# A change to a kernel

A Trainium2 kernel in raw Bass. Each change is traced through the code before it is run; then its result is given, and at the end why.

## The inputs

From the reference program:

~~~python
D_MODEL = 1024
BATCH = 1
SEQ = 128
DEPTH = 2
DEC_BATCH = 1
DEC_SEQ = 512
PAST_LEN = 128
GRID_W = 64
N_MIXERS = 2
N_DA = (DEPTH + 1) // 2
N_ML = DEPTH // 2
DA_HEADS = 8
DA_DK = 64
DA_DV = 2 * DA_DK
DA_QK = DA_HEADS * 2 * DA_DK
DA_V = DA_HEADS * DA_DV
ML_HEADS = 4
ML_DK = D_MODEL // 2 // ML_HEADS
ML_DV = D_MODEL // ML_HEADS
ML_QK = ML_HEADS * ML_DK
ML_V = ML_HEADS * ML_DV
ML_GATES = 2 * 2 * ML_HEADS
ML_IN = 2 * ML_QK + 2 * ML_V + ML_GATES
ML_CHUNK = 64
CONV_W = 3
D_FF = 2816
Q_BLOCK = 128
ROPE_THETA = 10000.0
ALPHA = (2 * DEPTH) ** 0.25
BETA = (8 * DEPTH) ** -0.25
EPS = 1e-5
kernel_name = 'hybrid_diffattn_mlstm_dit_step'
~~~

The reference program's inputs, by name, type and shape:

~~~text
x_prompt: float32 [1, 128, 1024]
x_sample: float32 [1, 512, 1024]
c: float32 [1, 1024]
cache_k: float32 [1, 1, 128, 8, 2, 64]
cache_v: float32 [1, 1, 128, 8, 128]
state_C: float32 [1, 1, 2, 4, 128, 256]
state_n: float32 [1, 1, 2, 4, 128]
state_m: float32 [1, 1, 2, 4]
c_ctx: float32 [1024]
ada_w: float32 [2, 1024, 6144]
ada_b: float32 [2, 6144]
ln_g: float32 [2, 2, 1024]
ln_b: float32 [2, 2, 1024]
da_w_qkv: float32 [1, 1024, 3072]
da_lam: float32 [1, 4, 64]
da_subln: float32 [1, 128]
da_w_o: float32 [1, 1024, 1024]
ml_w_in: float32 [1, 1024, 3088]
ml_conv_w: float32 [1, 3, 1024]
ml_conv_b: float32 [1, 1024]
ml_b_gate: float32 [1, 16]
ml_norm_w: float32 [1, 4, 256]
ml_w_out: float32 [1, 1024, 1024]
ffn_w_up: float32 [2, 1024, 5632]
ffn_conv_w: float32 [2, 3, 5632]
ffn_conv_b: float32 [2, 5632]
ffn_w_down: float32 [2, 2816, 1024]
~~~

## The kernel

This version passes the check below. Parts that the changes do not touch are left out, as marked.

~~~python
import math
from contextlib import ExitStack
import numpy as np
import concourse.bass as bass
from concourse import mybir
F32 = mybir.dt.float32
F32R = mybir.dt.float32r
ALU = mybir.AluOpType
ACT = mybir.ActivationFunctionType
AX = mybir.AxisListType
P = 128
D = 1024
KT = D // P
# ... lines 14 to 19 left out
GH = DFF // P // 2
# ... lines 21 to 24 left out
DEPTH = 2
ALPHA = (2 * DEPTH) ** 0.25
EPS = 1e-5
LAM_INIT = 0.8 - 0.6 * math.exp(-0.3 * 0)
QSCALE = DK ** -0.5
KSCALE = MDK ** -0.5
NMOD = 6 * KT
NB = 10
# ... lines 33 to 39 stand in the diff
V_FCW = V_LNB + DEPTH * 2 * KT
V_FCB = V_FCW + DEPTH * 2 * 3 * 2 * GH
V_MCW = V_FCB + DEPTH * 2 * 2 * GH
V_MCB = V_MCW + 3 * KT
V_SUB = V_MCB + KT
# ... lines 45 to 50 left out
NV = V_COND + 2 * KT
# ... lines 52 to 108 left out
ML_ORDER = [at for _, at in sorted((_ml_unit(what, h), 6 * h + c) for h in range(ML_HEADS)
                                   for c, what in enumerate(("q", "k", "v0", "v1", "o0", "o1")))]
GCOL = ((0, 4), (32, 12), (64, 0), (96, 8))
def hybrid_step(nc, a, o):
    ctx = ExitStack()
    with ctx:
        def sb(name, shape, dt=F32, scope=ctx):
            return scope.enter_context(nc.sbuf_tensor(name, shape, dt))
        def ps(name, shape, scope=ctx):
            return scope.enter_context(nc.psum_tensor(name, shape, F32))
        def sem(name):
            return ctx.enter_context(nc.semaphore(name))
# ... lines 121 to 126 left out
        vec = sb("vec", [P, NV])
        ident = sb("ident", [P, P])
        ones = sb("ones", [P, P])
        mean_w = sb("mean_w", [P, P])
        cond = sb("cond", [P, KT, 2])
        mods = sb("mods", [P, DEPTH * NMOD, 2])
# ... lines 133 to 135 left out
        xb = sb("xb", [P, KT])
        nst = sb("nst", [P, 2, ML_HEADS])
        mst = sb("mst", [P, 1])
        sx = sb("sx", [P, TP + 2])
        ss = sb("ss", [P, TP])
# ... lines 141 to 147 stand in the diff
            fus = [sb(f"fus{k}", [P, TP + 2], F32, s) for k in range(2)]
            fcv = [sb(f"fcv{k}", [P, TP], F32, s) for k in range(2)]
            fsg = sb("fsg", [P, TP], F32, s)
            fpr = sb("fpr", [P, TP], F32, s)
            sqj = [sb(f"sqj{k}", [P, TP], F32, s) for k in range(2)]
            with ExitStack() as g:
# ... lines 154 to 165 stand in the diff
            Qh = [sb(f"Qh{k}", [P, TP], F32R, s) for k in range(2)]
            Ql = [sb(f"Ql{k}", [P, TP], F32R, s) for k in range(2)]
            KW = TP - 2 + PAST
            Kh = [sb(f"Kh{k}", [P, KW], F32R, s) for k in range(2)]
            Kl = [sb(f"Kl{k}", [P, KW], F32R, s) for k in range(2)]
# ... lines 171 to 221 left out
        pj = [ps(f"pj{k}", [P, 2, 512]) for k in range(1)]
        with ExitStack() as s:
            pj.append(ps("pj1", [P, 2, 512], s))
            st_mu = ps("st_mu", [P, 2, 512], s)
# ... lines 226 to 238 stand in the diff
            psO = ps("psO", [P, 512], s)
        with ExitStack() as s:
            mS = ps("mS", [P, 2, 512], s)
            mT = ps("mT", [P, 2, 512], s)
            mO = ps("mO", [P, 2, 512], s)
        vec_in, const_in, perm_in, rope_in, ckv_in = (
            sem(n) for n in ("vec_in", "const_in", "perm_in", "rope_in", "ckv_in"))
        w_landed = [sem(f"w_landed{k}") for k in range(2)]
        w_hi, w_lo = sem("w_hi"), sem("w_lo")
        tile_done = sem("tile_done")
        pj_copied = sem("pj_copied")
        pj_added = sem("pj_added")
        aw_landed = [sem(f"aw_landed{k}") for k in range(AS)]
        xin = [sem(f"xin{j}") for j in range(KT)]
        fw_landed = [sem(f"fw_landed{k}") for k in range(FS)]
        fw_used, frow_copied, frow_turned = sem("fw_used"), sem("frow_copied"), sem("frow_turned")
        mods_ready = sem("mods_ready")
        mur_ready, side_ready = sem("mur_ready"), sem("side_ready")
# ... lines 257 to 263 stand in the diff
            sem(n) for n in ("sx_ready", "mu_done", "musq_ready", "sq_ready", "ss_ready", "va_done", "var_ready", "rstd_ready",
                             "rstd_psum", "xn_ready"))
        conv_ready, silu_ready, prod_ready, g_hi, g_ready = (
            sem(n) for n in ("conv_ready", "silu_ready", "prod_ready", "g_hi", "g_ready"))
        out_done, y_ready = sem("out_done"), sem("y_ready")
        lam_prod, lam_exp = sem("lam_prod"), sem("lam_exp")
        sc_done, nmax_ready, exp_ready, att_ready = (sem(n) for n in ("sc_done", "nmax_ready", "exp_ready", "att_ready"))
        t_full, t_free = sem("t_full"), sem("t_free")
        at_hi = sem("at_hi")
        roped, qk_hi, qk_ready, v_hi = (sem(n) for n in ("roped", "qk_hi", "qk_ready", "v_hi"))
        kv_out = [sem("k_out"), sem("v_out")]
        ck_split, sc_part = sem("ck_split"), sem("sc_part")
        ckc_hi = sem("ckc_hi")
        o_full, o_free, osq_ready, onorm, rms_ready = (
            sem(n) for n in ("o_full", "o_free", "osq_ready", "onorm", "rms_ready"))
        (wg_in, wg_clear, tri_in, wgh_ready, wg_ready, g_done, g_copied, ax_ready, ln_ready, lf_ready, a_ready, gm_ready, gx_ready,
         gq_ready, ab_ready, mt_full, mt_free, ms_done, ma_ready, mk_ready, me_ready, mat_hi, mo_full, mo_free,
         msq_ready, mrstd, mconv, msilu, mq_hi, ml_split, mc_hi, c0_in, c0_split, mv_full, mv_hi, mv_lo, c_out, mout_done, sig_ready) = (
            sem(n) for n in (
# ... lines 283 to 286 left out
        block = ctx.enter_context(nc.Block())
        def U(v):
            return v // 2, v % 2
        def loop(eng, n, body):
            with eng.Fori(0, n) as i:
                body(i)
        @block.sync
        def _(sp):
            sp.dma_start(vec[:, :], a["vecs"]).then_inc(vec_in, 16)
            sp.dma_start(ident[:, :], a["mats"][:, 0]).then_inc(const_in, 16)
# ... lines 297 to 300 left out
            def load_ada(units):
                for u in units:
                    if u >= AS:
                        sp.wait_ge(aw_used, u - AS + 1)
                    sp.dma_start(awr[u % AS][:, :, :].rearrange("p a n -> p (a n)"), a["w_ada"][u]).then_inc(aw_landed[u % AS], 16)
            def load_block(n, first=False):
                for k in range(FS):
                    if not first:
                        sp.wait_ge(fw_used, 4 * n + k - 3)
                    sp.dma_start(fwr[k][:, :, :].rearrange("p a n -> p (a n)"), a["w_ada"][bass.ds(4 * NB + 4 * n + k, 1)].rearrange(
                        "a p n -> p (a n)")).then_inc(fw_landed[k], 16)
            def load_qkv(v):
                load(a["w_qkv"][v], v // 2, v % 2, D, first=v < 2)
            def load_run(w, base, n, width, at=0):
                def body(i):
                    load_pair(w, base, i, width, at)
                loop(sp, n // 2, body)
            def load_pair(w, base, i, width, at):
                for k in range(2):
                    load(w[bass.ds(2 * i + k + at, 1)].rearrange("a p n -> p (a n)"), base // 2 + i, k, width)
# ... lines 321 to 334 left out
            load_ada(range(39, 4 * NB))
            load_qkv(5)
            load_run(a["w_qkv"], 6, 3 * DA_HEADS - 6, D, at=6)
            load_run(a["w_wo"], U_WO, KT, D)
            def load_ffn(layer, base):
                for half in range(2):
                    b = base + half * (2 * GH + KT)
                    at = (2 * layer + half) * 2 * GH
                    if layer:
                        load_run(a["w_up"], b, 2 * GH, D, at=at)
                    else:
                        for i in range(3):
                            load_pair(a["w_up"], b, i, D, at)
                        if half == 0:
                            sp.wait_ge(tile_done, b + 3)
                        load_block(7 * half, first=half == 0)
                        with sp.Fori(3, 9) as i:
                            load_pair(a["w_up"], b, i, D, at)
                            load_block(i + (7 * half - 2))
                        for i in range(9, GH):
                            load_pair(a["w_up"], b, i, D, at)
                    load_run(a["w_dn"], b + 2 * GH, KT, WMAX, at=(2 * layer + half) * KT)
# ... lines 357 to 359 left out
            for v, at in enumerate(ML_ORDER):
                load(a["w_mlin"][at], (U_MLIN + v) // 2, v % 2, D)
# ... lines 362 to 373 left out
        @block.gpsimd
        def _(pool):
            nc.gpsimd.memset(ones[:, :], 1.0)
            nc.gpsimd.memset(mean_w[:, :], 1.0 / D).then_inc(ones_ready, 1)
            def split_run(base, n, width):
                def body(i):
                    for k in range(2):
                        pool.wait_ge(w_hi, base + 2 * i + k + 1)
                        nc.gpsimd.tensor_tensor(wlo[k][:, 0:width], wraw[k][:, 0:width],
                                                whi[k][:, 0:width].bitcast(F32), ALU.subtract).then_inc(w_lo, 1)
                loop(pool, n // 2, body)
            def split_ffn(base, n, first):
                b = base + 2 * GH + KT
                for j in range(KT):
                    if j == 0:
                        pool.wait_ge(w_hi, base + first + 1)
                        nc.gpsimd.tensor_tensor(wnl[:, :], wraw[0][:, 0:D], wnh[:, :].bitcast(F32), ALU.subtract).then_inc(w_lo, 1)
                    else:
                        split_one(base + first + j, D)
                    residual(j)
                split_run(base + first + KT, 2 * GH - first - KT, D)
                split_run(base + 2 * GH, KT, WMAX)
                split_run(b, 2 * GH, D)
                out_split(b + 2 * GH, n, WMAX, 0)
            def output_lo(src, h_inst):
                def body(j):
                    pool.wait_ge(h_hi, KT * h_inst + j + 1)
                    lo, x, hi = (t[:, bass.ds(j, 1), :].rearrange("p a t -> p (a t)") for t in (Hl, src, Hh))
                    nc.gpsimd.tensor_tensor(lo, x, hi.bitcast(F32), ALU.subtract).then_inc(o_ready, 1)
                loop(pool, KT, body)
            def out_split(base, n, width, first):
                for i in range(first, KT):
                    k = i % 2
                    pool.wait_ge(w_hi, base + i + 1)
# ... lines 408 to 413 left out
            def add_square(n, j):
                pool.wait_ge(sq_ready, KT * n + j + 1)
                if j == 1:
                    if n:
                        pool.wait_ge(va_done, n)
                    nc.gpsimd.tensor_tensor(ss[:, :], sqj[0][:, :], sqj[1][:, :], ALU.add).then_inc(ss_ready, 1)
                else:
                    pool.wait_ge(ss_ready, ADDS * n + j - 1)
                    nc.gpsimd.tensor_tensor(ss[:, :], ss[:, :], sqj[j % 2][:, :], ALU.add).then_inc(ss_ready, 1)
# ... lines 423 to 426 left out
            def residual(j):
                nc.gpsimd.tensor_scalar(X[:, j, :], X[:, j, :], xa[:, j:j + 1], xb[:, j:j + 1], ALU.mult,
                                        ALU.add).then_inc(x_ready, 1)
# ... lines 430 to 463 left out
        @block.tensor
        def _(pe):
            mm = nc.tensor.matmul
            def tile(pair, k, ks, n_k=KT, src=None, pairs=1, read=None, spare=None):
# ... lines 468 to 476 left out
                for j in ks:
                    wh, wl = (w[:, j * P:(j + 1) * P] for w in spare or (whi[k], wlo[k]))
                    for n, (w, x) in enumerate(((wh, hi), (wh, lo), (wl, hi))):
                        for c in range(2):
                            last = mm(out[:, c, 0:HALF], w, x[:, j, c * HALF:(c + 1) * HALF],
                                      start=(j == 0 and n == 0), stop=(j == n_k - 1 and n == 2))
                if ks[-1] == n_k - 1:
                    last.then_inc(tile_done, 1)
            FULL = range(KT)
            def first_pair(pair, n_k, ready, base, src=None, reads=((), ())):
                for j in range(n_k):
# ... lines 488 to 520 stand in the diff
                if n:
                    pe.wait_ge(rstd_psum, n)
                for c in range(2):
                    mm(st_mu[:, c, 0:HALF], mean_w[:, :], sx[:, c * HALF:(c + 1) * HALF], start=True, stop=False)
                pe.wait_ge(ss_ready, ADDS * (n + 1))
                for c in range(2):
                    mm(st_va[:, c, 0:HALF], mean_w[:, :], ss[:, c * HALF:(c + 1) * HALF], start=True, stop=False)
                pe.wait_ge(pj_added, 2 + KT * (RUNS[n] + 1))
                for c in range(2):
                    last = mm(st_mu[:, c, 0:HALF], mean_w[:, :], X[:, LAST, c * HALF:(c + 1) * HALF], start=False, stop=True)
                last.then_inc(mu_done, 1)
                pe.wait_ge(sq_ready, KT * (n + 1))
                for c in range(2):
                    last = mm(st_va[:, c, 0:HALF], mean_w[:, :], sqj[LAST % 2][:, c * HALF:(c + 1) * HALF], start=False, stop=True)
                last.then_inc(va_done, 1)
            def ffn(layer, base, h_inst):
                for half in range(2):
                    b = base + half * (2 * GH + KT)
                    def up(i, spare=None):
                        for k in range(2):
                            tile(b // 2 + i, k, FULL, pairs=2, read=(pj_copied, copied + 2 * i + k - 1), spare=None if k else spare)
                    copied, added = 3 * DA_HEADS + (2 * layer + half) * 2 * GH + layer * 6 * ML_HEADS, KT * (1 + 2 * layer + half + layer)
                    pe.wait_ge(pj_added, added + 2)
                    if half == 0:
                        first_pair(b // 2, KT, h_ready, KT * h_inst)
                        up(1, (wnh, wnl))
                    else:
                        up(0)
                        up(1)
                    if layer:
# ... lines 551 to 566 stand in the diff
                            tile((b + 2 * GH) // 2 + i, k, range(GH), GH, (Gh, Gl), pairs=2, read=(pj_added, added + 2 * i + k + 1))
                    d = (b + 2 * GH) // 2
                    for k, js in ((0, range(GH - 1)), (1, range(4)), (0, (GH - 1,)), (1, range(4, GH))):
                        for j in js:
                            pe.wait_ge(g_ready, GH * (2 * layer + half) + j + 1)
                            tile(d, k, [j], GH, (Gh, Gl), pairs=2, read=(pj_copied, copied + 2 * GH - 1 + k))
# ... lines 573 to 588 stand in the diff
                idx, par, i = 5 * h + st, h % 2, QT[st]
                if idx > 0:
                    pe.wait_ge(exp_ready, idx)
                if idx == 1:
                    pe.wait_ge(mods_ready, 1)
# ... lines 594 to 600 left out
                for at, k0, k1, m in spans:
                    r = slice(DK * m, DK * (m + 1))
                    if i < 4 and at == 640:
                        pe.wait_ge(sc_part, 4 * h + i + 1)
                    for n, (q, kk) in enumerate(((Qh, Kh), (Qh, Kl), (Ql, Kh))):
                        last = mm(psS[:, at:at + k1 - k0], q[par][r, q0:q0 + P], kk[par][r, k0:k1],
                                  start=(n == 0), stop=(n == 2))
                    if i < 4 and at == 512:
# ... lines 609 to 613 left out
            def turn(h, st):
# ... lines 615 to 617 left out
                for c in range(1 if st == 0 else 5):
                    last = nc.tensor.transpose(psT[:, :, :].rearrange("p a b -> p (a b)")[:, c * P:(c + 1) * P],
                                               pr[idx % 2][:, 0, c * P:(c + 1) * P], ident[:, :])
                last.then_inc(t_full, 1)
            def swap(which, n):
# ... lines 623 to 625 left out
                mm(psT[:, 0, :], perm[:, :], src[:, L0:L0 + LAT], start=True, stop=True).then_inc(t_full, 1)
            def values_ctx(h):
# ... lines 628 to 631 left out
                for n, (v_, t_) in enumerate(((Vh, Aph), (Vh, Apl), (Vl, Aph))):
                    last = mm(psO[:, 0:CTX], v_[par][:, 5, :], t_[:, :], start=(n == 0), stop=(n == 2))
                last.then_inc(o_full, 1)
            def values_lat(h):
# ... lines 636 to 638 left out
                for c in range(5):
                    for n, (v_, t_) in enumerate(((Vh, Ah), (Vh, Al), (Vl, Ah))):
                        last = mm(psO[:, :], v_[par][:, c, :], t_[:, c, :], start=(c == 0 and n == 0),
                                  stop=(c == 4 and n == 2))
                last.then_inc(o_full, 1)
            def rms(h):
                pe.wait_ge(osq_ready, h + 1)
                t_wait(USE["r", h])
                for c in range(2):
                    last = mm(psT[:, c, 0:HALF], ones[:, :], ss[:, c * HALF:(c + 1) * HALF], start=True, stop=True)
                last.then_inc(t_full, 1)
            def turn_v(h):
                pe.wait_ge(pj_copied, 3 * h + 3)
                t_wait(USE["v", h])
                for c in range(5):
                    col = L0 + c * P if c < 4 else C0
                    last = nc.tensor.transpose(psT[:, :, :].rearrange("p a b -> p (a b)")[:, c * P:(c + 1) * P],
                                               v32[:, col:col + P], ident[:, :])
# ... lines 657 to 711 left out
                    qkv(q2, [4, 5, 6])
            first_pair(0, KT, h_ready, 0, reads=((), ()))
            ada_block(4)
            pe.wait_ge(perm_in, 16)
            swap("q", 0)
# ... lines 717 to 737 stand in the diff
            values_lat(DA_HEADS - 1)
            rms(DA_HEADS - 1)
            def project_out(base, n, copied, added):
                pe.wait_ge(pj_copied, copied)
                first_pair(base // 2, KT, o_ready, KT * n, reads=[(pj_added, added + k + 1) for k in range(2)])
                project_rest(base, added)
            def project_rest(base, added):
                with pe.Fori(1, KT // 2) as i:
                    for k in range(2):
                        tile(base // 2 + i, k, FULL, pairs=2, read=(pj_added, added + 2 * i + k + 1))
# ... lines 748 to 763 left out
            def gates(j):
                for n, (x, w) in enumerate(((Hh, wgh), (Hl, wgh), (Hh, wgl))):
                    for c in range(2):
                        last = mm(mS[0:GROWS, c, 0:HALF], w[:, j, :], x[:, j, c * HALF:(c + 1) * HALF],
                                  start=(j == 0 and n == 0), stop=(j == KT - 1 and n == 2))
                return last
            def rows(h, d):
# ... lines 771 to 773 left out
                pick_h = ident[r, 32 * d + h:32 * d + h + 1].to_broadcast([ML_HEADS, P])
                mm(flatT[:, 0:LAT], pick_h, Ar[r, L0:L0 + LAT], start=True, stop=True)
                mm(flatT[:, LAT:LAT + P], pick_h, Ar[r, C0:C0 + CTX], start=True, stop=True).then_inc(mt_full, 1)
            def gate_tables():
                pe.wait_ge(gx_ready, 1)
                m_wait(("g", 0))
                for q, t in enumerate((3, 4, 5)):
                    for i in range(5):
                        c = L0 + i * P if i < 4 else C0
                        at = 64 * (5 * q + i)
                        nc.tensor.transpose(flatT[:, at:at + GR], gr[t][:, c:c + P], ident[0:GR, 0:GR])
                nc.tensor.transpose(flatT[:, 64 * G_WS:64 * G_WS + GR], gr[1][:, C0:C0 + CTX], ident[0:GR, 0:GR]).then_inc(mt_full, 1)
            def m_scores(h, st):
# ... lines 787 to 793 left out
                for bank, (k0, k1) in enumerate(spans):
                    for n, (q, kk) in enumerate(((mQh, mKh), (mQh, mKl), (mQl, mKh))):
                        last = mm(mS[:, bank, 0:k1 - k0], q[:, q0:q0 + P], kk[:, k0:k1], start=(n == 0), stop=(n == 2))
                last.then_inc(ms_done, 1)
            def m_turn(h, st):
                pe.wait_ge(ma_ready, 5 * h + st + 1)
                m_wait(("t", 5 * h + st))
                for c in range(1 if st == 0 else 6):
                    last = nc.tensor.transpose(flatT[:, c * P:(c + 1) * P], mA[:, c * P:(c + 1) * P], ident[:, :])
                last.then_inc(mt_full, 1)
            def m_turn_v(h, w):
# ... lines 805 to 810 left out
                for c in range(5):
                    col = L0 + c * P if c < 4 else C0
                    last = nc.tensor.transpose(flatO[:, c * P:(c + 1) * P], v[:, col:col + P], ident[:, :])
                last.then_inc(mv_full, 1)
            def m_turn_k(h):
                m_wait(("k", h))
                nc.tensor.transpose(flatT[:, 0:P], h32[1][:, C0:C0 + CTX], ident[:, :]).then_inc(mt_full, 1)
            def m_values(h, part):
# ... lines 819 to 825 left out
                for w in range(2):
# ... lines 827 to 832 left out
                    for c, (vh, vl, th, tl) in enumerate(terms):
                        for n, (v_, t_) in enumerate(((vh, th), (vh, tl), (vl, th))):
                            last = mm(mO[:, w, 0:P if part == 0 else 2 * P], v_, t_, start=(c == 0 and n == 0),
                                      stop=(c == len(terms) - 1 and n == 2))
                last.then_inc(mo_full, 1)
            def m_states(h):
                pe.wait_ge(mt_free, MUSE["k", h] + 1)
                m_wait(("n", h))
                for d in range(2):
                    last = mm(mT[:, d, 0:MDV + 2], kw[:, d, :], vc[:, :], start=True, stop=True)
                last.then_inc(mt_full, 1)
            def m_mean(h):
                pe.wait_ge(mo_free, 3 * h + 3)
                m_wait(("c", h))
                for c in range(2):
                    for w in range(2):
                        last = mm(mT[:, c, 0:HALF], ones[:, :], hO[:, w, c * HALF:(c + 1) * HALF], start=(w == 0), stop=(w == 1))
                last.then_inc(mt_full, 1)
            def m_square_sum(h):
                pe.wait_ge(msq_ready, h + 1)
                m_wait(("s", h))
                for c in range(2):
                    for w, sq in enumerate((ss[:, c * HALF:(c + 1) * HALF], rs[:, c, :])):
                        last = mm(mT[:, c, 0:HALF], ones[:, :], sq, start=(w == 0), stop=(w == 1))
# ... lines 857 to 946 left out
        @block.scalar
        def _(act):
# ... lines 949 to 958 left out
            def h_build(inst, n):
                for j in range(KT):
# ... lines 961 to 963 left out
                    for t0, t1, m in SPANS:
                        fn(h32[j % 2][:, t0:t1], X[:, j, t0:t1], ACT.Identity, scale=la[:, j, m:m + 1], bias=lb[:, j, m:m + 1])
# ... lines 966 to 982 left out
            def acc_tiles(base, n, width, last_width):
                for j in range(KT):
                    if j < KT - 2:
                        split(base // 2 + j // 2 + 1, j % 2, width)
                    elif last_width:
                        split(base // 2 + KT // 2, j % 2, last_width)
                    square(n, j)
            def out_tiles(base, width=D, last_width=D):
                def body(i):
                    for k in range(2):
                        split(base // 2 + i + 1, k, width)
                loop(act, KT // 2 - 1, body)
                if last_width:
                    for k in range(2):
                        split(base // 2 + KT // 2, k, last_width)
            def ffn(layer, base, last=False):
                for half in range(2):
                    b = base + half * (2 * GH + KT)
                    cnt = (2 * layer + half) * GH
                    def body(i, width=D):
                        if half == 0 and isinstance(i, int) and i == 0:
                            act.wait_ge(w_landed[0], 16 * (b // 2 + 2))
                            nc.scalar.copy(wnh[:, :], wraw[0][:, 0:D]).then_inc(w_hi, 1)
                        if not isinstance(i, int) or cnt + i > 0:
                            act.wait_ge(conv_ready, 2 * cnt + 2 * i)
                        evac(b // 2 + i, 0, fus[0][:, 1:TP + 1], pairs=2)
                        if half or not isinstance(i, int) or i > 0:
                            split(b // 2 + i + 1, 0, width)
                        evac(b // 2 + i, 1, fus[1][:, 1:TP + 1], pairs=2)
                        split(b // 2 + i + 1, 1, width)
                        act.wait_ge(conv_ready, 2 * cnt + 2 * i + 1)
                        fn(fsg[:, :], fcv[0][:, :], ACT.Silu).then_inc(silu_ready, 1)
                        act.wait_ge(prod_ready, cnt + i + 1)
                        g = Gh[:, bass.ds(i, 1), :].rearrange("p a t -> p (a t)") if not isinstance(i, int) else Gh[:, i, :]
                        nc.scalar.copy(g, fpr[:, :]).then_inc(g_hi, 1)
                    body(0)
                    with act.Fori(1, GH - 1) as i:
# ... lines 1020 to 1027 left out
            fn(cond[:, :, :].rearrange("p a b -> p (a b)"), vec[:, V_COND:V_COND + 2 * KT], ACT.Silu).then_inc(cond_ready, 1)
# ... lines 1029 to 1196 left out
            def m_exps(h, st):
# ... lines 1198 to 1203 left out
                for d in range(2):
                    bias = gq[:, G_MAX + i, d, h:h + 1]
                    at = 0 if i == 4 else i * P
# ... lines 1207 to 1210 left out
                    last = fn(mW[:, d, at:at + P], am[:, d, i * P:(i + 1) * P], ACT.Exp, bias=bias)
# ... lines 1212 to 1223 left out
            def m_out(h, part):
# ... lines 1225 to 1227 left out
                at, w = (C0, P) if part == 0 else (L0 + (part - 1) * 2 * P, 2 * P)
                nc.scalar.copy(hO[:, :, at:at + w], mO[:, :, 0:w]).then_inc(mo_free, 1)
# ... lines 1230 to 1237 left out
            def m_k_hi(h):
                n0 = vec[:, V_N0:V_N0 + 2 * ML_HEADS].rearrange("p (d h) -> p d h", d=2)[:, :, h]
# ... lines 1240 to 1381 left out
                    act.wait_ge(xn_ready, KT * 3 + j + 1)
                fn(X[:, j, :], X[:, j, :], ACT.Identity, scale=xa[:, j:j + 1], bias=xb[:, j:j + 1]).then_inc(y_ready, 1)
        @block.vector
        def _(dve):
# ... lines 1386 to 1405 stand in the diff
            def mod(layer, which):
                at = layer * NMOD + which * KT
                return mods[:, at:at + KT, :]
            def coefficients(ln, shift=None, scale=None):
                at = (2 * ln[0] + ln[1]) * KT
                g, b = vec[:, V_LNG + at:V_LNG + at + KT], vec[:, V_LNB + at:V_LNB + at + KT]
# ... lines 1412 to 1418 left out
                ts(la[:, :, :], scale, 1.0, None, ALU.add)
                dve.drain()
                tt(lb[:, :, :], la[:, :, :], b[:, :, None].to_broadcast([P, KT, 2]), ALU.mult)
                dve.drain()
                tt(lb[:, :, :], lb[:, :, :], shift, ALU.add)
                tt(la[:, :, :], la[:, :, :], g[:, :, None].to_broadcast([P, KT, 2]), ALU.mult)
# ... lines 1425 to 1429 left out
            def gated(base, gate, acc):
# ... lines 1431 to 1435 left out
                def tile(j, k):
                    dve.wait_ge(tile_done, base + j + 1)
                    for bank, c0, c1, at, m in PIECES:
                        x = X[:, bass.ds(j, 1), at:at + c1 - c0].rearrange("p a t -> p (a t)")
                        gt = mods[:, bass.ds(gate + j, 1), m]
                        last = stt(out=x, in0=pj[k][:, bank, c0:c1], scalar=gt, in1=x, op0=ALU.mult, op1=ALU.add)
                    last.then_inc(pj_added, 1)
                if not acc:
                    def body(i):
                        for k in range(2):
                            tile(2 * i + k, k)
                        dve.drain()
                    loop(dve, KT // 2, body)
                    return
                for j in range(KT):
                    tile(j, j % 2)
                    if j < LAST:
                        dve.drain()
                        tt(sx[:, 0:TP], sx[:, 0:TP], X[:, j, :], ALU.add).then_inc(sx_ready, 1)
                        dve.drain()
            def layer_norm(n):
# ... lines 1457 to 1459 left out
                stt(out=sx2, in0=rs[:, :, :], scalar=-1.0, in1=st_va[:, :, 0:HALF], op0=ALU.mult, op1=ALU.add)
                dve.drain()
                ts(sx[:, 0:TP], sx[:, 0:TP], 0.0, EPS, ALU.max, ALU.add).then_inc(var_ready, 1)
# ... lines 1463 to 1472 left out
            def ffn(layer, base):
# ... lines 1474 to 1477 left out
                for half in range(2):
                    b = base + half * (2 * GH + KT)
                    cnt = (2 * layer + half) * GH
                    w0 = V_FCW + (2 * layer + half) * 3 * 2 * GH
                    b0 = V_FCB + (2 * layer + half) * 2 * GH
                    copied = 3 * DA_HEADS + layer * 6 * ML_HEADS + 2 * cnt
                    def body(i):
                        for k in range(2):
                            f, c = fus[k], fcv[k]
                            dve.wait_ge(pj_copied, copied + 2 * i + k + 1)
                            tap = [col(w0 + 2 * GH * t + 2 * i + k) for t in range(3)]
                            ts(c[:, :], f[:, 1:TP + 1], tap[1], col(b0 + 2 * i + k), ALU.mult, ALU.add)
                            dve.drain()
                            stt(out=c[:, :], in0=f[:, 0:TP], scalar=tap[0], in1=c[:, :], op0=ALU.mult, op1=ALU.add)
                            dve.drain()
                            stt(out=c[:, :], in0=f[:, 2:TP + 2], scalar=tap[2], in1=c[:, :], op0=ALU.mult,
                                op1=ALU.add).then_inc(conv_ready, 1)
                        dve.drain()
                        dve.wait_ge(silu_ready, cnt + i + 1)
                        tt(fpr[:, :], fsg[:, :], fcv[1][:, :], ALU.mult).then_inc(prod_ready, 1)
                        dve.drain()
                        dve.wait_ge(g_hi, cnt + i + 1)
                        gh, gl = (g[:, bass.ds(i, 1), :].rearrange("p a t -> p (a t)") for g in (Gh, Gl))
                        tt(gl, fpr[:, :], gh.bitcast(F32), ALU.subtract).then_inc(g_ready, 1)
                    if layer:
# ... lines 1503 to 1517 stand in the diff
                        if layer == 0:
                            coefficients((0, 1), mod(1, 0), mod(1, 1))
                        else:
                            coefficients((1, 1))
                    gated(b + 2 * GH, layer * NMOD + 5 * KT, half == 1)
# ... lines 1523 to 1541 stand in the diff
                build_lo(j)
            dve.wait_ge(vec_in, 16)
            lv = vec[:, V_LAM:V_LAM + 4 * DK].rearrange("p (a b) -> p a b", a=4)
            tt(lamp[:, :, :], lv[:, 0:4:2, :], lv[:, 1:4:2, :], ALU.mult)
            dve.drain()
            nc.vector.tensor_reduce(lam[:, 0:2], lamp[:, :, :], AX.X, ALU.add).then_inc(lam_prod, 1)
            ts(lam[:, 6:7], vec[:, V_SUB:V_SUB + 1], 1.0 - LAM_INIT, None, ALU.mult)
            dve.wait_ge(lam_exp, 1)
            stt(out=lam[:, 4:5], in0=lam[:, 3:4], scalar=-LAM_INIT, in1=lam[:, 2:3], op0=ALU.add, op1=ALU.subtract)
# ... lines 1551 to 1558 left out
            def combine(h, st):
# ... lines 1560 to 1568 left out
                stt(out=p_[:, 0, 0:w], in0=p_[:, 1, 0:w], scalar=sm[:, 8:9], in1=p_[:, 0, 0:w], op0=ALU.mult,
                    op1=ALU.add).then_inc(att_ready, 1)
# ... lines 1571 to 1578 left out
            def rotate(which, n):
# ... lines 1580 to 1585 left out
                tt(x, x, sx[:, 0:LAT], ALU.add).then_inc(roped, 1)
# ... lines 1587 to 1608 left out
            def head(h):
# ... lines 1610 to 1630 left out
                    rotate("k", h + 1)
                combine(h, 3)
                nmax(h, 4)
                turned(h, 3)
                if nxt:
# ... lines 1636 to 1652 stand in the diff
                head(h)
            combine(DA_HEADS - 1, 4)
            turned(DA_HEADS - 1, 4)
            normalise(DA_HEADS - 1)
            coefficients((0, 0), mod(0, 3), mod(0, 4))
# ... lines 1658 to 1663 left out
            def gate_columns():
# ... lines 1665 to 1668 left out
                for r, c in GCOL:
                    stt(out=gtmp[r:r + 4, :], in0=vec[r:r + 4, V_BG + c:V_BG + c + 4], scalar=1.0, in1=ident[r:r + 4, r:r + 4],
                        op0=ALU.mult, op1=ALU.mult, accum_out=gbias[r:r + 4, :])
                dve.drain()
                for d in range(2):
                    r, c = 32 * d, V_M0 + ML_HEADS * d
                    stt(out=gtmp[r:r + 4, :], in0=vec[r:r + 4, c:c + 4], scalar=1.0, in1=ident[r:r + 4, r:r + 4],
# ... lines 1676 to 1692 left out
            ts(mKh[:, TP - 2:TP - 2 + P], ident[:, :], 1.0, None, ALU.mult)
            ts(mKl[:, TP - 2:TP - 2 + P], ident[:, :], 0.0, None, ALU.mult)
# ... lines 1695 to 1699 left out
            def gate_rows():
# ... lines 1701 to 1710 left out
                for span in (lat, ctx_):
                    scan(b[:, span], ones_.to_broadcast([GR, span.stop - span.start]), gr[0][:, span], 0.0, ALU.mult, ALU.add)
                dve.drain()
                for span, rev in ((lat, lat_rev), (ctx_, ctx_rev)):
                    scan(O32m[back, 2, rev], ones[back, 0:1].to_broadcast([4, span.stop - span.start]), O32m[back, 0, rev], 0.0,
                         ALU.mult, ALU.add)
# ... lines 1717 to 1729 left out
                tt(gr[5], mx, b, ALU.add)
                for d, c in ((0, C0 + CTX - 1), (1, C0)):
                    r = slice(32 * d, 32 * d + 4)
                    ts(gnb[r, :], O32m[r, 3, c:c + 1], -1.0, math.log(KSCALE), ALU.mult, ALU.add)
                    last = tt(mst[r, :], O32m[r, 3, c:c + 1], O32m[r, 2, c:c + 1], ALU.add)
# ... lines 1735 to 1743 left out
            def m_mask(h, d):
# ... lines 1745 to 1748 left out
                tt(am[:, d, :].rearrange("p (i k) -> p i k", i=5), t, trm[:, d, None, :].to_broadcast([P, 5, P]),
                   ALU.add).then_inc(mt_free, 1)
            def m_combine(h, st):
# ... lines 1752 to 1763 left out
                if i < 4:
                    tt(mdn[:, 0:2], mdn[:, 0:2], mdn[:, 2:4], ALU.add)
# ... lines 1766 to 1785 left out
                stt(out=mA[:, d0:d0 + P], in0=mW[:, 1, d0:d0 + P], scalar=mdn[:, 7:8], in1=mA[:, d0:d0 + P], op0=ALU.mult,
                    op1=ALU.add).then_inc(ma_ready, 1)
# ... lines 1788 to 1796 left out
            def m_conv(h, w):
# ... lines 1798 to 1804 left out
                ts(c[:, :], sx[:, 1:TP + 1], tap[1], col(V_MCB + 4 * w + h), ALU.mult, ALU.add)
                dve.drain()
                stt(out=c[:, :], in0=sx[:, 0:TP], scalar=tap[0], in1=c[:, :], op0=ALU.mult, op1=ALU.add)
                dve.drain()
                stt(out=c[:, :], in0=sx[:, 2:TP + 2], scalar=tap[2], in1=c[:, :], op0=ALU.mult,
                    op1=ALU.add).then_inc(mconv, 1)
# ... lines 1811 to 1813 left out
            def m_k_lo(h):
                n0 = vec[:, V_N0:V_N0 + 2 * ML_HEADS].rearrange("p (d h) -> p d h", d=2)[:, :, h]
# ... lines 1816 to 1830 left out
            def m_centre(h):
                dve.wait_ge(mt_full, MUSE["c", h] + 1)
                for w in range(2):
                    x = hO[:, w, :].rearrange("p (a b) -> p a b", a=2)
                    last = stt(out=x, in0=mT[:, :, 0:HALF], scalar=-1.0 / MDV, in1=x, op0=ALU.mult, op1=ALU.add)
# ... lines 1836 to 1924 left out
def _layout(x):
# ... lines 1926 to 1931 left out
    pick = lambda v, h: cols(v)[:, order[h]]
    fcw, fcb = x["ffn_conv_w"], x["ffn_conv_b"]
    rows = lambda v: np.broadcast_to(v.reshape(1, -1), (P, v.size))
    vec = [cols(x["ada_b"])] + [cols(x["ln_g"]), cols(x["ln_b"])]
# ... lines 1936 to 1978 left out
~~~

## The check

Each version is built for the chip and then run in the instruction-level simulator with its race detector on. The run must end, and the outputs must be finite and agree with the reference within bounds. A version can fail by a data race, a semaphore race, a deadlock, NaN or inf, wrong values, a read of memory that it has not written, or a refusal by the build. The simulator fills memory that was never written with NaN and refuses most reads of bytes that still belong to an earlier tile.

## Change 1, to the kernel above

~~~diff
--- before.py
+++ after.py
@@ -33,7 +33,8 @@
 NF = DEPTH * NMOD // 4 - NB
 AS = 11
 FS = 4
-ROWS = 98
+RUN = 7
+PAD = 30
 V_ADAB = 0
 V_LNG = V_ADAB + DEPTH * NMOD
 V_LNB = V_LNG + DEPTH * 2 * KT
@@ -141,7 +142,7 @@
         rs = sb("rs", [P, 2, HALF])
         h32t = sb("h32t", [P, 2, TP])
         h32 = [h32t[:, k, :] for k in range(2)]
-        pick = sb("pick", [P, 2])
+        pick = sb("pick", [P, 2 * RUN])
         with ExitStack() as s:
             Gh = sb("Gh", [P, GH, TP], F32R, s)
             Gl = sb("Gl", [P, GH, TP], F32R, s)
@@ -154,12 +155,14 @@
                 wnh = sb("wnh", [P, D], F32R, g)
                 wnl = sb("wnl", [P, D], F32R, g)
             fwr = [sb(f"fwr{k}", [P, 2, 512], F32, s) for k in range(FS)]
-            frow = sb("frow", [ROWS, 512], F32, s)
+            frow = sb("frow", [P, 512], F32, s)
+            condf = sb("condf", [P, KT, PAD + 32], F32, s)
         with ExitStack() as s:
             awr = [sb(f"awr{k}", [P, 2, 512], F32, s) for k in range(5)]
             behind = sb("behind", [P, 9448], F32, s)
             awr += [sb(f"awr{k}", [P, 2, 512], F32, s) for k in range(5, AS)]
-            arow = [sb(f"arow{k}", [ROWS, 512], F32, s) for k in range(2)]
+            arow = sb("arow", [P, 512], F32, s)
+            conda = sb("conda", [P, KT, PAD + 32], F32, s)
         with ExitStack() as s:
             O32 = sb("O32", [P, KT, TP], F32, s)
             v32 = sb("v32", [P, TP], F32, s)
@@ -226,13 +229,12 @@
             st_va = ps("st_va", [P, 2, 512], s)
         with ExitStack() as s:
             pspare = ps("pspare", [P, 2, 512], s)
-            pmod = ps("pmod", [P, 4 * NB, 2], s)
-            pspare1 = ps("pspare1", [P, 512], s)
-            prow = [ps(f"prow{k}", [ROWS, 512], s) for k in range(2)]
+            pmod = [ps(f"pmod{k}", [P, 4, 2 * RUN], s) for k in range(2)]
+            prow = [ps(f"prow{k}", [P, 512], s) for k in range(2)]
         with ExitStack() as s:
             pspare2 = ps("pspare2", [P, 2, 512], s)
-            pfrow = ps("pfrow", [ROWS, 512], s)
-            pfmod = ps("pfmod", [P, 4 * NF, 2], s)
+            pfrow = ps("pfrow", [P, 512], s)
+            pfmod = ps("pfmod", [P, 4, 2 * RUN], s)
         with ExitStack() as s:
             psS = ps("psS", [P, 3 * 512], s)
             psT = ps("psT", [P, 2, 512], s)
@@ -257,7 +259,7 @@
         coef_ready, x_scaled = sem("coef_ready"), sem("x_scaled")
         aw_used = sem("aw_used")
         row_copied, row_turned = sem("row_copied"), sem("row_turned")
-        cond_ready, rows_clear, ones_ready = sem("cond_ready"), sem("rows_clear"), sem("ones_ready")
+        cond_ready, cond_padded, ones_ready = sem("cond_ready"), sem("cond_padded"), sem("ones_ready")
         h32_ready, h_hi, h_ready = sem("h32_ready"), sem("h_hi"), sem("h_ready")
         o_ready, x_ready = sem("o_ready"), sem("x_ready")
         sx_ready, mu_done, musq_ready, sq_ready, ss_ready, va_done, var_ready, rstd_ready, rstd_psum, xn_ready = (
@@ -488,33 +490,30 @@
                     pe.wait_ge(ready, base + j + 1)
                     for k in range(2):
                         tile(pair, k, [j], n_k, src, pairs=2, read=reads[k])
-            def ada_block(n):
-                if n > 1:
-                    pe.wait_ge(row_copied, n - 1)
+            def block(b, n, out, conds, bufs, landed, used, at):
                 for kp in range(4):
-                    u = 4 * n + kp
-                    pe.wait_ge(aw_landed[u % AS], 16 * (u // AS + 1))
+                    u = at + kp
+                    pe.wait_ge(landed[u % len(bufs)], 16 * (u // len(bufs) + 1))
                     for r in range(2):
                         g = 32 * ((2 * kp + r) % 4)
-                        last = mm(prow[n % 2][g:g + 2, :], cond[:, 2 * kp + r, :], awr[u % AS][:, r, :], start=(kp < 2), stop=(kp >= 2))
-                    last.then_inc(aw_used, 1)
-            def ada_turn(n):
-                pe.wait_ge(row_copied, n + 1)
+                        last = mm(out[g:g + 32, :], conds[:, 2 * kp + r, PAD - 2 * b:PAD - 2 * b + 32], bufs[u % len(bufs)][:, r, :],
+                                  start=(b == 0 and kp < 2), stop=(b == n - 1 and kp >= 2))
+                    last.then_inc(used, 1)
+            def ada_block(n):
+                k = 0 if n < 4 else 1
+                block(n - 4 * k, 6 if k else 4, prow[k], conda, awr, aw_landed, aw_used, 4 * n)
+            def ada_turn(k):
+                pe.wait_ge(row_copied, k + 1)
+                w = 12 if k else 8
                 for q in range(4):
-                    last = mm(pmod[:, 4 * n + q, :], arow[n % 2][:, q * P:(q + 1) * P], pick[0:ROWS, :], start=True, stop=True)
+                    last = mm(pmod[k][:, q, 0:w], arow[:, q * P:(q + 1) * P], pick[:, 0:w], start=True, stop=True)
                 last.then_inc(row_turned, 1)
             def ffn_block(n):
-                for kp in range(4):
-                    pe.wait_ge(fw_landed[kp], 16 * (n + 1))
-                    for r in range(2):
-                        g = 32 * ((2 * kp + r) % 4)
-                        last = mm(pfrow[g:g + 2, :], cond[:, 2 * kp + r, :], fwr[kp][:, r, :], start=(kp < 2), stop=(kp >= 2))
-                    last.then_inc(fw_used, 1)
-            def ffn_turn(n):
-                pe.wait_ge(frow_copied, n + 1)
+                block(n % RUN, RUN, pfrow, condf, fwr, fw_landed, fw_used, 4 * n)
+            def ffn_turn(half):
+                pe.wait_ge(frow_copied, half + 1)
                 for q in range(4):
-                    last = mm(pfmod[:, bass.ds(4 * n + q, 1), :].rearrange("p a b -> p (a b)"), frow[:, q * P:(q + 1) * P], pick[0:ROWS, :],
-                              start=True, stop=True)
+                    last = mm(pfmod[:, q, :], frow[:, q * P:(q + 1) * P], pick[:, :], start=True, stop=True)
                 last.then_inc(frow_turned, 1)
             def layer_norm_stats(n):
                 pe.wait_ge(sx_ready, LAST * (n + 1))
@@ -551,16 +550,13 @@
                         with pe.Fori(2, GH) as i:
                             up(i)
                     else:
-                        up(2)
                         if half == 0:
-                            pe.wait_ge(rows_clear, 2)
-                        ffn_block(7 * half)
-                        with pe.Fori(3, 9) as i:
+                            pe.wait_ge(cond_padded, 2)
+                        for i in range(2, 2 + RUN):
                             up(i)
-                            ffn_turn(i + (7 * half - 3))
-                            ffn_block(i + (7 * half - 2))
+                            ffn_block(RUN * half + i - 2)
                         up(9)
-                        ffn_turn(7 * half + 6)
+                        ffn_turn(half)
                         up(10)
                     def down(i):
                         for k in range(2):
@@ -573,16 +569,10 @@
                     with pe.Fori(1, KT // 2) as i:
                         down(i)
             pe.wait_ge(ones_ready, 1)
-            pe.wait_ge(cond_ready, 1)
-            pe.wait_ge(rows_clear, 1)
-            ada_block(0)
-            ada_block(1)
+            pe.wait_ge(cond_padded, 1)
+            for n in range(4):
+                ada_block(n)
             ada_turn(0)
-            ada_block(2)
-            ada_turn(1)
-            ada_block(3)
-            ada_turn(2)
-            ada_turn(3)
             def qkv(v, ks):
                 tile(v // 2, v % 2, ks)
             def scores(h, st):
@@ -717,21 +707,16 @@
             swap("k", 0)
             qkv(2, [0, 1, 2, 3])
             ada_block(5)
-            ada_turn(4)
             qkv(2, [4, 5, 6, 7])
             ada_block(6)
-            ada_turn(5)
             qkv(3, [0, 1])
             ada_block(7)
-            ada_turn(6)
             qkv(3, [2, 3])
             ada_block(8)
-            ada_turn(7)
             qkv(3, [4, 5])
             ada_block(9)
-            ada_turn(8)
             qkv(3, [6])
-            ada_turn(9)
+            ada_turn(1)
             for h in range(DA_HEADS):
                 head(h)
             turn(DA_HEADS - 1, 4)
@@ -1386,20 +1371,27 @@
             tt, ts, stt = nc.vector.tensor_tensor, nc.vector.tensor_scalar, nc.vector.scalar_tensor_tensor
             def col(i, n=1):
                 return vec[:, bass.ds(i, n)] if not isinstance(i, int) else vec[:, i:i + n]
-            def add_bias(pm, t0, t1, base=0):
-                b = vec[:, V_ADAB + t0:V_ADAB + t1]
-                last = tt(mods[:, t0:t1, :], pm[:, t0 - base:t1 - base, :], b[:, :, None].to_broadcast([P, t1 - t0, 2]), ALU.add)
-                if t1 == 4 * NB:
+            def add_bias(pm, t0, n):
+                pm4 = pm[:, :, 0:2 * n].rearrange("p q (b m) -> p b q m", m=2)
+                m4 = mods[:, t0:t0 + 4 * n, :].rearrange("p (b q) m -> p b q m", q=4)
+                b4 = vec[:, V_ADAB + t0:V_ADAB + t0 + 4 * n].rearrange("p (b q) -> p b q", q=4)
+                last = tt(m4, pm4, b4[:, :, :, None].to_broadcast([P, n, 4, 2]), ALU.add)
+                if t0 == 16:
                     last.then_inc(mods_ready, 1)
                 dve.drain()
-            def copy_rows(n):
-                dve.wait_ge(aw_used, 4 * (n + 1))
-                if n > 1:
-                    dve.wait_ge(row_turned, n - 1)
-                nc.vector.tensor_copy(arow[n % 2][:, :], prow[n % 2][:, :]).then_inc(row_copied, 1)
-            def copy_block(n):
-                dve.wait_ge(fw_used, 4 * n + 4)
+            def copy_rows(k):
+                dve.wait_ge(aw_used, 4 * NB if k else 16)
+                if k:
+                    dve.wait_ge(row_turned, 1)
+                nc.vector.tensor_copy(arow[:, :], prow[k][:, :]).then_inc(row_copied, 1)
+            def copy_block(half):
+                dve.wait_ge(fw_used, 4 * RUN * (half + 1))
                 nc.vector.tensor_copy(frow[:, :], pfrow[:, :]).then_inc(frow_copied, 1)
+            def pad_cond(t):
+                nc.vector.memset(t[:, :, :], 0.0)
+                dve.drain()
+                dve.wait_ge(cond_ready, 1)
+                nc.vector.tensor_copy(t[:, :, PAD:PAD + 2], cond[:, :, :]).then_inc(cond_padded, 1)
             def build_lo(j):
                 dve.wait_ge(h_hi, j + 1)
                 tt(Hl[:, j, :], h32[j % 2][:, :], Hh[:, j, :].bitcast(F32), ALU.subtract).then_inc(h_ready, 1)
@@ -1503,15 +1495,13 @@
                         loop(dve, GH, body)
                     else:
                         if half == 0:
-                            nc.vector.memset(pfrow[:, :], 0.0).then_inc(rows_clear, 1)
-                        loop(dve, 2, body)
-                        with dve.Fori(2, 9) as i:
-                            body(i)
-                            copy_block(i + (7 * half - 2))
+                            pad_cond(condf)
+                        loop(dve, 9, body)
+                        copy_block(half)
                         with dve.Fori(9, GH) as i:
                             body(i)
-                        dve.wait_ge(frow_turned, 7 * half + 7)
-                        add_bias(pfmod, 4 * (NB + 7 * half), 4 * (NB + 7 * half + 7), 4 * NB)
+                        dve.wait_ge(frow_turned, half + 1)
+                        add_bias(pfmod, 4 * (NB + RUN * half), RUN)
                     if half == 0:
                         dve.wait_ge(x_ready, KT * (2 * layer + 1))
                     if half:
@@ -1523,19 +1513,16 @@
             nc.vector.memset(xa[:, :], 0.0).then_inc(pj_added, 1)
             nc.vector.memset(xb[:, :], 0.0).then_inc(pj_added, 1)
             dve.wait_ge(const_in, 16)
-            tt(pick[:, :], ident[:, 0:2], ident[:, 32:34], ALU.add)
-            for k in range(2):
-                nc.vector.memset(prow[k][:, :], 0.0)
-            dve.drain()
-            tt(pick[:, :], pick[:, :], ident[:, 64:66], ALU.add)
-            dve.drain()
-            tt(pick[:, :], pick[:, :], ident[:, 96:98], ALU.add).then_inc(rows_clear, 1)
+            pad_cond(conda)
+            tt(pick[:, :], ident[:, 0:2 * RUN], ident[:, 32:32 + 2 * RUN], ALU.add)
+            for g in (64, 96):
+                dve.drain()
+                tt(pick[:, :], pick[:, :], ident[:, g:g + 2 * RUN], ALU.add)
             for k in range(2):
                 clear_pads(h32[k])
-            for n in range(4):
-                copy_rows(n)
-            dve.wait_ge(row_turned, 4)
-            add_bias(pmod, 0, 2 * KT)
+            copy_rows(0)
+            dve.wait_ge(row_turned, 1)
+            add_bias(pmod[0], 0, 4)
             ts(la[:, :, :], mod(0, 1), 1.0, None, ALU.add)
             ts(lb[:, :, :], mod(0, 0), 1.0, None, ALU.mult).then_inc(coef_ready, 1)
             for j in range(KT):
@@ -1636,17 +1623,14 @@
                     k_lo(h + 1)
                 if prev:
                     normalise(h - 1)
-            copy_rows(4)
             dve.wait_ge(rope_in, 16)
             rotate("q", 0)
             q_lo(0)
             rotate("k", 0)
-            copy_rows(5)
             k_lo(0)
-            for n in range(6, NB):
-                copy_rows(n)
-            dve.wait_ge(row_turned, NB)
-            add_bias(pmod, 2 * KT, 4 * NB)
+            copy_rows(1)
+            dve.wait_ge(row_turned, 2)
+            add_bias(pmod[1], 2 * KT, 6)
             for j in range(KT):
                 clear_pads(O32[:, j, :])
             for h in range(DA_HEADS):
~~~

### Trace

1. The hunks in order.
 - Constants: `ROWS` goes, `RUN = 7` and `PAD = 30` come.
 - `pick` widens to 14 columns.
 - `frow` becomes 128 rows, and `condf` [P,8,62] follows it. One `arow` replaces two, followed by `conda`.
 - PSUM: `pmod` becomes two [P,4,14] tensors, `pspare1` goes, and `prow` and `pfrow` get 128 rows.
 - Semaphore `rows_clear` becomes `cond_padded`.
 - PE: `block`, `ada_block`, `ada_turn`, `ffn_block`, `ffn_turn`, their calls and the ffn loop.
 - DVE: `add_bias`, `copy_rows`, `copy_block`, `pad_cond`, the ffn loop, the prologue and the calls before the heads.

2. Does the window place the right columns? `pad_cond` puts `cond` in columns 30 and 31. Block b reads `PAD - 2 * b` to +32. For b=0 this is 30..61, with cond at window columns 0,1. For b=3 it is 24..55, cond at 6,7. For b=6 it is 18..49, cond at 12,13. The tensor is 62 wide, so all are in bounds. Output rows g+2b and g+2b+1 get the product, and the other rows get finite weights times zero.

3. Are the accumulation flags sound? kp=0 writes g=0,32; kp=1 writes 64,96; kp=2 writes 0,32; kp=3 writes 64,96. `start` is true only for b=0, kp<2, once per quadrant. The Trainium skill's PSUM page says the clear covers the bank times the quadrants written, so the start at g=32 leaves quadrant 0 alone. Later blocks add. All 32 rows of each quadrant are written, so dropping the memset of `prow` and `pfrow` leaves no unwritten row for the 128-row copies.

4. Does the turn select correctly? `pick` sums ident at 0, 32, 64 and 96, each 14 wide, so `pick[p,c]` is 1 where p mod 32 = c. `pmod[k][:, q, 2b+m]` then holds the four-quadrant sum for block b. Widths are 8 for four blocks, 12 for six and 14 for seven. The four starts in one bank accumulate nothing afterwards. `add_bias` maps (b,q) to tile 4b+q: 0..15 for blocks 0-3, 16..39 for 4-9, 40..67 and 68..95 for the ffn halves. Each operand has three free dimensions, and only `pm4` is in PSUM. `t0 == 16` equals `2 * KT`, so `mods_ready` fires once, with the second group.

5. Is `pick` ready for PE, now that `cond_padded` fires before it is built? `ada_turn(0)` waits `row_copied` 1, set by `copy_rows(0)`, which stands after the pick chain on the VectorE queue; that queue is strict FIFO and two drains separate the three adds. Closed. `conda` is memset, drained, filled behind `cond_ready`, then announced.

6. Reuse of the first-phase buffers. Blocks 0-3 use `prow[0]`, and `copy_rows(0)` waits `aw_used` 16. Blocks 4-9 use `prow[1]`, and `copy_rows(1)` waits 40 and `row_turned` 1, so the single `arow` has been read. No block overwrites a row tensor still to be copied. Weight loads need `aw_used` only, and PE issues the blocks in the old order. Within each group PE no longer waits for row copies between them, so the removed waits open no cycle. SBUF there was 4096 bytes of `arow`; now it is 2048+1984 = 4032, inside the old span.

7. The ffn run. PE does up(2), block 0, ..., up(8), block 6, up(9), turn. The SP loads run pair 2, block 0, pair 3, block 1, up to pair 8, block 6. `block` waits `fw_landed[kp]` at 16(n+1), since u=4n+kp. DVE runs bodies 0..8, then waits `fw_used` 28 (56 in half 1); up(9) needs its weights and copies out of pj, and not `copy_block`, so nothing circles. Half 1 starts `pfrow` at block 7, after `ffn_turn(0)` waited `frow_copied` 1. `copy_block(1)` follows the DVE wait on `frow_turned` 1. `ffn_turn(1)` overwrites `pfmod` after `frow_copied` 2, which follows the first `add_bias` on DVE. All close.

8. `condf` grows its scope by 1984 bytes. Its PE reads wait `cond_padded` 2. `g` holds only `wnh` and `wnl`, 8 KiB, while the four `fwr` take 16 KiB, so `condf` lies beyond them. The total of the scopes is not printed, and no overflow is shown.

9. Banks. `pj0` takes 0-1. The old scope was pspare 2-3, pmod 4, pspare1 5, prow 6-7, which fits eight banks only with one bank per small tensor. Now `pmod[0]` is 4 and `pmod[1]` is 5. In the attention scope psS is 2-4, psT 5-6, psO 7. So `pmod[1]` lies on `psT[:, 0]`. Does `swap("q", 0)` or `swap("k", 0)` collide? Both write bank 5 before `ada_turn(1)`. That turn waits `row_copied` 2, set after both `rotate` calls on DVE. Closed, as far as DVE does those reads; the inner lines of `rotate` are left out.

10. Does a later psT write meet the DVE read of `pmod[1]`? `scores` waits `mods_ready` at idx 1. A `turn(0, 0)` needs softmax weights that DVE combines after `add_bias`, so it is ordered. `turn_v(0)` waits only `pj_copied` 3 and its psT slot; its safety depends on what that slot wait covers, or on whether `head` issues it after the idx 1 scores. The body of `head` is left out, so this stays the open risk, with no printed line showing the wrong order.

11. `mods` consumers: `la` and `lb` need tiles 0..15, complete after `row_turned` 1. Gates and later shifts are read after the second and ffn `add_bias` calls on the same DVE queue. That holds.

12. Weighing: arithmetic, windows, flags, counts and reuse close. The riskiest new access is `pmod[1]` in bank 5; `mods_ready` before the idx 1 scores and the `row_copied` wait close its printed neighbours, while `turn_v(0)` remains possible as a race. The forecast is a pass, with a data race as the main alternative.

Verdict before the run: it passes the check (chance of passing: 62 in 100).

### Result

The version failed with a data race.

~~~text
PsumBankConflict: PSUM bank conflict (core 0): PE WRITE(psT) and the earlier DVE READ(pmod1) both use PSUM bank 5, partitions 0-31, and nothing orders them: the earlier instruction is DVE instruction #41 and engine PE is only synchronized with DVE instructions through #40.
Prior Instruction I-12415 : DVE TensorTensor wait:S[row_turned]>=2 out=[dt.float32@mods_set+32:[[192, 128], [1, 48]]] in=[dt.float32@pmod1_set:[[56, 128], [2, 6], [14, 4], [1, 2]], dt.float32@vec_set+16:[[857, 128], [1, 24], [0, 2]]] op=AluOpType.add  update:S[mods_ready]++1
Current Instruction I-1548 :  PE Matmult wait:S[t_free]>=2 out=[dt.float32@psT_set:[[1024, 128], [1, 512]]] in=[dt.float32@h32t_set+130:[[1288, 128], [1, 512]], dt.float32@perm_set:[[128, 128], [1, 128]]] start_tensor_calc=True stop_tensor_calc=True tile_size=(128, 128) tile_position=(0, 0)  update:S[t_full]++1
~~~

## Trying a fix

The current instruction is a PE matmul of `perm` into `psT[:, 0]`, so it is a `swap`. Its source at +130 is `h32[0]` at `L0`, and it waits `t_free` 2, so it is likely the query swap of head 1, issued inside `head(0)`. The prior one, DVE #41, is `add_bias(pmod[1], 2 * KT, 6)`, which waits `row_turned` 2. Splitting `pmod` put `pmod[1]` in bank 5, where `psT` begins. `ada_turn(1)` orders PE behind `copy_rows(1)`, apparently #40, but not behind the read that follows it. The wait for `mods_ready` stands only at idx 1, too late for this swap. PE must see `mods_ready` 1 before any head writes `psT`. A wait right after `ada_turn(1)` covers every such write, `turn_v(0)` included, and keeps the tensors.

~~~diff
--- before.py
+++ after.py
@@ -718,4 +718,5 @@
             qkv(3, [6])
             ada_turn(1)
+            pe.wait_ge(mods_ready, 1)
             for h in range(DA_HEADS):
                 head(h)
~~~

Instruction #41 itself raises `mods_ready`, so all PE work in the heads now follows the read of bank 5. The wait adds no cycle: `add_bias` needs only `row_turned` 2, which `ada_turn(1)` raises just before, and `ada_turn(1)` already waited for the DVE work through `copy_rows(1)`. No count or space total changes. What remains is a fault hidden later, above all the early memset of `condf` or its space. A pass is likely. Chance of passing: 82 in 100.

The patched version passed the check.

The run confirms that the pair it reported is gone and that no other fault shows in the simulator; the patched version was not run on a chip. The wait cures the fault, since `add_bias` itself raises `mods_ready`. It gives up the overlap of that read with any head work that PE issues before its first `psT` write; the body of `head` is left out, so whether the idx 0 scores are such work is not shown. A wait inside `swap` for head 1 could keep some of it, if no earlier `psT` write stands in the left-out lines.

## Why change 1 failed

The rule is that a wait on a copy covers that copy and the earlier compute work on its queue, and not a read that follows it. Another engine may write the same bank and quadrant only when that write is ordered after the last read there, for example by a wait or a chain of waits. The message names the matmul of `perm` into `psT` and the read of `pmod1`; that the matmul is the query swap of head 1 is inferred, because the calls inside `head` are left out. Before the change `pmod` sat in bank 4, under `psS`, and `pspare1` kept bank 5 empty, so the wait at `if idx == 1:` could suffice.

A chip is exposed too, not run: the Trainium skill's page "PSUM — Partial Sum Buffer" gives a PE write and a DVE read on one bank and quadrant at the same time as a collision, and the swap could also overwrite unread modulation values.

The trace in hindsight. Step 9 found the right overlap, `pmod[1]` on `psT[:, 0]`, but tested only `swap("q", 0)` and `swap("k", 0)`. Step 10 then tried `scores`, `turn` and `turn_v`, and not the swaps for head 1. The printed DVE code has `rotate("k", h + 1)` after `def head(h)`, which points to swaps for the next head during head 0.

Two printed facts pointed at the fault. The wait for `mods_ready` at idx 1 suits a tensor under `psS`, not one under `psT`. And `pspare1` was a one-bank spacer; step 1 listed its removal, and step 9 counted it in the bank map without asking what it protected.

Step 12 left `turn_v(0)` as the remaining race; the run reported a swap instead. Its claim that the `row_copied` wait helps to close the neighbours of `pmod[1]` fails for later `psT` writes, because that wait orders PE after `copy_rows(1)` and not after the read in `add_bias`. The patched version adds the wait that step 10 could not find in the printed lines. The counts in steps 6 and 7, 4032 bytes and `fw_used` 28 and 56, recount correctly.

To carry over. When a change removes a PSUM spacer or moves a tensor to another bank, list every later writer of that bank, including work prefetched for the next head, and find for each one a wait, or a chain of waits, that puts it after the tensor's last read, not merely after the copy before it.
